# A change to a kernel

A Trainium2 kernel in Tile. Each change is traced through the code before it is run; then its result is given, and at the end why.

## The inputs

From the reference program:

~~~python
D_MODEL = 1024
BATCH = 1
SEQ = 256
DEPTH = 2
MLA_HEADS = 8
MLA_Q_RANK = 256
MLA_KV_RANK = 128
MLA_NOPE = 64
MLA_ROPE = 32
MLA_V = 64
MOBA_HEADS = 8
MOBA_HEAD_DIM = 64
MOBA_BLOCK = 256
MOBA_TOPK = 3
MOBA_Q_CHUNK = 32
RET_HEADS = 4
RET_QK_DIM = 64
RET_V_DIM = 128
RET_CHUNK = 128
RET_THETA = 10000.0
ROPE_THETA = 500000.0
PARTIAL_ROPE_DIV = 4
ATTN_Q_BLOCK = 128
D_FF = 4 * D_MODEL
NORM_EPS = 1e-6
GN_EPS = 1e-5
NEG_INF = -1e30
MOBA_W = MOBA_HEADS * MOBA_HEAD_DIM
RET_QK_W = RET_HEADS * RET_QK_DIM
RET_V_W = RET_HEADS * RET_V_DIM
MLA_OUT_W = MLA_HEADS * MLA_V
IN_SPLIT_SIZES = (MLA_Q_RANK, MLA_KV_RANK, MLA_ROPE,
                  MOBA_W, MOBA_W, MOBA_W,
                  RET_QK_W, RET_QK_W, RET_V_W, RET_V_W,
                  D_MODEL, D_MODEL, D_MODEL)
IN_COLS = sum(IN_SPLIT_SIZES)
IN_SPLIT_IDX = tuple(int(i) for i in np.cumsum(IN_SPLIT_SIZES)[:-1])
GRID_W = 64
PLE_DIM = 256
EPS = 1e-6
GLA_HEADS = 4
GLA_DK = 128
GLA_DV = 256
def setup_inputs(seed=0):
    out = dict(first_inputs(seed))
    for name, value in second_inputs(seed + 1).items():
        if name != "x":
            out[name + "_2"] = value
    return out
def setup_inputs(seed=0):
    import zlib
    import numpy as np
    out = dict(_drawn_inputs(seed))
    spreads = {}
    factors = {'mla_q_norm': 8.0,
     'mla_kv_norm': 5.047,
     'ret_gn_w': 3.911,
     'ret_gn_b': 3.734,
     'g_q_norm_2': 8.0,
     'g_k_norm_2': 8.0}
    for name, (base, spread) in spreads.items():
        noise = np.random.default_rng([zlib.crc32(name.encode()), seed]).standard_normal(out[name].shape)
        drawn = base * np.exp(spread * noise) if base else spread * noise
        out[name] = __import__('jax').numpy.asarray(drawn.astype(out[name].dtype))
    for name, factor in factors.items():
        out[name] = (out[name] * factor).astype(out[name].dtype)
    return out
~~~

## The kernel

This version passes the check below. Parts that the changes do not touch are left out, as marked.

~~~python
import math
import numpy as np
import concourse.bass as bass
import concourse.tile as tile
from concourse import mybir
F32 = mybir.dt.float32
F32R = mybir.dt.float32r
BF16 = mybir.dt.bfloat16
I32 = mybir.dt.int32
AF = mybir.ActivationFunctionType
ALU = mybir.AluOpType
AX = mybir.AxisListType
P = 128
D = 1024
NT = 2
SEQ = 256
EPS = 1e-6
RS = -0.5 * D**0.5
GN_EPS = 1e-5
NB = dict(wst=4, whi=16, wlo=16, F=10, A=8, N=6, row=3, aT=5, half=2)
NEG = -1e30
FFN = 2816
# ... lines 23 to 42 left out
NCONST = _off
def _constants():
# ... lines 45 to 55 left out
    def tables(dim, theta):
        e = (np.arange(0, dim, 2, dtype=f) / f(dim)).astype(f)
        inv = f(1.0) / np.power(np.float64(theta), e.astype(np.float64)).astype(f)
        ang = np.arange(SEQ, dtype=f)[:, None] * inv[None, :]
        return np.cos(ang), np.sin(ang)
# ... lines 61 to 88 left out
        self.feed, self.key, self.w, self.K, self.cols, self.k0, self.per = feed, key, w, K, cols, k0, per
        self.width = sum(n for _, n in cols)
# ... lines 91 to 103 left out
        self.chunk, self.f, self.K = chunk, f, chunk.K
# ... lines 105 to 109 left out
class _Feed:
# ... lines 111 to 121 left out
    def load_next(self):
        if self.to_load:
            c, k = self.to_load.pop()
            self.loaded.append(self.net.load(c.w, c.k0 + k, min(c.per, c.K - k), c.cols))
# ... lines 126 to 134 left out
    def pump(self):
        if self.to_split and self.free >= 2:
            self.split_next()
    def settle(self):
        self.free, self.freed = self.free + self.freed, 0
class _Net:
# ... lines 141 to 147 left out
        self.sp = pool("small")
        self.ps = pool("psum", space=bass.MemoryType.PSUM)
# ... lines 150 to 155 left out
    def nm(self, s):
        self.n += 1
        return f"{self.part}_{s}_{self.n}"
    def page(self, shape, dt=F32, name="pg"):
        tag = name if name in NB else self.stream
        return self.ap.tile(shape, dt, tag=tag, name=self.nm(name), bufs=NB[tag])
    def small(self, shape, name="sm"):
        return self.sp.tile(shape, F32, tag="sm" + self.stream, name=self.nm(name), bufs=16)
    def acc(self, name="acc"):
        return self.ps.tile([P, 512], F32, tag="acc", name=self.nm(name), bufs=3)
    def psum(self, tag, shape=(P, 512)):
        return self.ps.tile(list(shape), F32, tag=tag, name=self.nm(tag), bufs={"s": 2, "tr": 2, "o": 1}[tag])
    def load(self, w, k0, nk, cols):
        w3 = w.rearrange("(k p) n -> p k n", p=P)
        st = self.wp.tile([P, nk, sum(n for _, n in cols)], F32, tag="wst", name=self.nm("wst"), bufs=NB["wst"])
        o = 0
        for c0, n in cols:
# ... lines 173 to 182 left out
    def behind(self, ins):
        traced = self.tc.nc.cur_bb.bb.instructions
        end = len(traced)
# ... lines 186 to 192 stand in the diff
            end = start
    def split_w(self, st):
        nc, was = self.nc, self.stream
        self.stream = "W"
        nk, width = st.shape[1:]
        pieces = [(slice(k, k + max(1, nk // 2)), slice(0, width)) for k in range(0, nk, max(1, nk // 2))]
        if width > 512:
            pieces = [(slice(0, 1), slice(c, c + 512)) for c in range(0, width, 512)]
        ops = [[] for _ in range(nk)]
        for ks, cs in pieces:
            x = st[:, ks, cs]
# ... lines 204 to 211 left out
    def chunk(self, w, K, cols, k0=0):
        return self.feed.take((w.tensor.name, w.offset, K, tuple(cols), k0))
    def mm(self, ps, lhs, ws, start=True, stop=True, piece=0):
        nc = self.nc
        n = len(lhs)
        for k in range(n):
            xh, xl = lhs[k]
            wh, wl = ws[k][piece]
            nc.tensor.matmul(ps, xh, wh, start=start and k == 0, stop=False)
            nc.tensor.matmul(ps, xh, wl, start=False, stop=False)
            nc.tensor.matmul(ps, xl, wh, start=False, stop=stop and k == n - 1)
            ws.read(k)
            if k % 2 or n == 1:
                self.feed.pump()
        self.feed.settle()
    def chunk_w(self, w, K, c0, width=256, k0=0):
# ... lines 228 to 240 left out
    def sum_w(self, y, ps, scale=1.0):
# ... lines 242 to 250 left out
    def split_T(self, src, hl, t, scale=1.0):
        nc = self.nc
        o = 0
        for hi, lo in hl:
            m = hi.shape[1]
            tr = self.psum("tr")
            for j in range(m):
                nc.tensor.transpose(tr[:, j * P : (j + 1) * P], src[:, o + j * P : o + (j + 1) * P], self.ident)
            o += m * P
            x = tr[:, : m * P].rearrange("p (k i) -> p k i", k=m)
            nc.scalar.activation(hi[:, :, t], x, AF.Copy, scale=scale)
            if scale == 1.0:
                nc.vector.tensor_tensor(lo[:, :, t], x, hi[:, :, t].bitcast(F32), op=ALU.subtract)
            else:
                nc.vector.scalar_tensor_tensor(lo[:, :, t], x, scale, hi[:, :, t].bitcast(F32), op0=ALU.mult, op1=ALU.subtract)
    def aT(self, nk=8):
        res = []
        for k in range(0, nk, 4):
            m = min(4, nk - k)
            x = self.ap.tile([P, m, 2, NT, P], F32R, tag="aT", name=self.nm("aT"), bufs=NB["aT"])
            res.append(_Parts(x))
        return res
# ... lines 273 to 286 stand in the diff
        nc.gpsimd.tensor_tensor(r0, m, self.mhalf[:, :n], op=ALU.pow)
        b = self.small([P, n])
        if n == 1:
            nc.vector.scalar_tensor_tensor(b, r0, m, r0, op0=ALU.mult, op1=ALU.mult)
        else:
            nc.vector.tensor_tensor(b, r0, r0, op=ALU.mult)
            nc.vector.tensor_tensor(b, b, m, op=ALU.mult)
        r = self.small([P, n])
        nc.vector.scalar_tensor_tensor(r, b, -3.0, r0, op0=ALU.add, op1=ALU.mult)
        return r
    def mean_eps(self, ss, width):
        n = ss.shape[-1]
        m = self.small([P, n])
        self.nc.gpsimd.tensor_scalar(m, ss, 1.0 / width, EPS, op0=ALU.mult, op1=ALU.add)
        return m
    def square(self, x, acc):
        n = x.shape[-1]
        j = self.ap.tile([P, 512], BF16, tag="junk", name=self.nm("junk"), bufs=1)
        self.nc.scalar.activation(j[:, :n], x, AF.Square, accum_out=acc)
    def sumsq(self, halves, eps=EPS):
        ss = self.small([P, 2])
        for i, x in enumerate(halves):
            self.square(x, ss[:, i : i + 1])
        m = self.small([P, 1])
        self.nc.vector.tensor_scalar(m, ss[:, 0:1], ss[:, 1:2], D * eps, op0=ALU.add, op1=ALU.add)
# ... lines 312 to 326 stand in the diff
            if rows:
                r = self.rstd(self.halves(x))
            for n in range(2):
# ... lines 330 to 340 stand in the diff
            self.part, self.stream = part, stream
            next(gen, None)
            self.part, self.stream = was
        return run
    def later(self, f, *args):
# ... lines 346 to 362 stand in the diff
        for t in range(NT):
            nk = t + 1
            per = 4 // nk
            rs = self.small([P, 8])
            o = self.psum("o")
            pts = []
            for h0 in range(0, 8, per):
                s = self.psum("s")
# ... lines 371 to 382 left out
                p3 = p.rearrange("p (h k) -> p h k", h=per)
# ... lines 384 to 389 left out
                self.copy(pt.rearrange("p a b -> p (a b)"), tr)
                for j in range(per):
                    for kt in range(nk):
                        nc.tensor.matmul(o[:, (h0 + j) * 64 : (h0 + j + 1) * 64], pt[:, j * nk + kt], v_of(kt, h0 + j), start=kt == 0, stop=kt == nk - 1)
            ri = self.small([P, 8])
# ... lines 395 to 398 left out
        return outs
    def branch_ks(self, outs):
        hl = self.aT(4)
# ... lines 402 to 408 stand in the diff
            wg = self.chunk(w_gate, 8, [(g0 + n * 512, 512)])
            ths = []
            for t in range(NT):
# ... lines 412 to 418 stand in the diff
            for t in range(NT):
                pb = self.acc()
                self.mm(pb, ok[t], wb)
                late()
                late = lambda: None
                step2()
                th = ths[t]
                if first:
                    m = self.page([P, 512])
                    merged.append(m)
                    nc.vector.scalar_tensor_tensor(m, th, 1.0, pb, op0=ALU.add, op1=ALU.mult)
                else:
                    m = merged[n * NT + t]
                    nc.vector.scalar_tensor_tensor(th, th, 1.0, pb, op0=ALU.add, op1=ALU.mult)
                    nc.vector.tensor_tensor(m, m, th, op=ALU.add)
                if last is not None:
                    late = self.later(self.split_T, m, last[n : n + 1], t, 0.5)
        return late
    def split(self, x, hi, lo, scale=1.0):
        nc = self.nc
        x4 = x.rearrange("p (k t i) -> p k t i", t=NT, i=P)
        nc.scalar.activation(hi, x4, AF.Copy, scale=scale)
        if scale == 1.0:
            nc.vector.tensor_tensor(lo, x4, hi.bitcast(F32), op=ALU.subtract)
        else:
            nc.vector.scalar_tensor_tensor(lo, x4, scale, hi.bitcast(F32), op0=ALU.mult, op1=ALU.subtract)
    def setup(self, consts):
        nc = self.nc
        self.mhalf = self.cp.tile([P, 16], F32, name="mhalf")
        nc.gpsimd.memset(self.mhalf, -0.5)
# ... lines 449 to 462 stand in the diff
            s = slice(h * 512, h * 512 + 512)
            self.nc.sync.dma_start(self.X[t][:, s], self.a["x"][0, t * P : (t + 1) * P, s])
    def tables(self):
# ... lines 466 to 472 stand in the diff
        self.neg_b = self.cp.tile([P, P], BF16, name="neg_b")
        nc.vector.tensor_copy(self.neg_b, self.cst["neg"])
    def block_consts(self, block, first, last):
        if block == self.block:
            return
# ... lines 478 to 484 stand in the diff
        w = c.shape[-1] // 2
        return c[:, t * w : (t + 1) * w]
    def weights1(self, l):
        a = self.a
# ... lines 489 to 498 stand in the diff
                yield x(w_in, c0 + n * 512)
                yield x(a[wb][l], n * 512, K=4)
        for n in range(2):
            yield x(a["w_out"][l], n * 512)
        up, dn = a["w_mlp_up"][l], lambda c: (a["w_mlp_down"][l], 4, [(0, 1024)], c * 4, 1, 2 * NT)
        yield x(up, 0)
        for c in range(1, 8):
            for i in range(2):
                yield up, 8, [(c * 512 + i * 256, 256)], 0, 4, 2
            if c < 7:
                yield dn(c - 1)
        yield dn(6)
        yield dn(7)
    def weights2(self, l):
        a = self.a
        w_in, x = a["w_in_2"][l], lambda w, c0, n=512, K=8: (w, K, [(c0, n)], 0, 2, NT)
# ... lines 515 to 521 left out
        for c0 in (2048, 2560, 4128, 3104, 3616):
            yield x(w_in, c0)
        for c0, wb in ((4640, "w_o_gla_2"), (5664, "w_o_attn_2")):
# ... lines 525 to 533 left out
        for c in range(2, NC):
            yield f(up, c * 256)
            yield f(up, FFN + c * 256)
            if c < NC - 1:
                yield dn(c - 2)
        for c in range(NC - 3, NC):
            yield dn(c)
        for n in range(2):
            yield x(a["w_ple_proj_2"][l], n * 512, K=2)
        for n in range(2):
            yield x(a["w_ple_gate_2"][l], n * 512)
    def layer1(self, l, hl, after, second=lambda: None):
        nc, a = self.nc, self.a
        w_in = a["w_in"][l]
# ... lines 548 to 608 stand in the diff
                self.copy(k[:, :, :64], p3[:, :, :64], "s")
                nc.vector.tensor_copy(k[:, :, 64:], kpe[t][:, None, :].to_broadcast([P, 4, 32]))
                if n == 0:
                    v = self.page([P, 8, 64])
                    v_sb[t].append(v)
# ... lines 614 to 623 stand in the diff
            for quad in src:
                tr = self.psum("tr")
                for j in range(4):
                    nc.tensor.transpose(tr[:96, j * P : (j + 1) * P], quad[:, j], self.ident)
                T = self.page([96, 4, P])
                self.copy(T.rearrange("p a b -> p (a b)"), tr[:96])
# ... lines 630 to 633 left out
        o = self.soft_causal(
# ... lines 635 to 638 left out
            "mla",
        )
        o_mla = self.branch_ks(o)
        self.part, self.stream = "retin", "F"
        self.block_consts("1", "decay", "decay")
        gnw = self.bcast(a["ret_gn_w"], l, 512)
        gnb = self.bcast(a["ret_gn_b"], l, 512)
        rqk, rv = [], []
        w = self.chunk(w_in, 8, [(1952, 512)])
        for t in range(NT):
# ... lines 649 to 662 stand in the diff
        for t in range(NT):
# ... lines 664 to 670 stand in the diff
        def parity_T(src):
            tr = self.psum("tr")
            n = src.shape[-1] // P
            for j in range(n):
                nc.tensor.transpose(tr[:, j * P : (j + 1) * P], src[:, j * P : (j + 1) * P], self.ident)
            return tr
        def padded(tr, c0, n):
# ... lines 678 to 681 left out
            self.copy(E[:64].rearrange("p a b -> p (a b)"), tr[:64, c0 : c0 + n * P], "s")
# ... lines 683 to 685 left out
        for t in range(NT):
            tr = parity_T(mo[0][t].rearrange("p h d -> p (h d)"))
            T = self.page([P, 4, P])
# ... lines 689 to 698 left out
        o_moba = self.branch_ks(o)
        def retention(hl):
            rqT, rkT = [], []
            for t in range(NT):
                tr = parity_T(rqk[t])
                T = self.page([P, 2, P])
# ... lines 705 to 709 left out
            for h in range(4):
# ... lines 711 to 713 left out
                pg = self.page([P, 384])
# ... lines 715 to 720 left out
            for t in range(NT):
# ... lines 722 to 729 left out
                mv = self.small([P, 4, 2])
                for h in range(4):
                    st = self.small([P, 6])
                    nc.vector.bn_stats(st, o[:, h * P : (h + 1) * P])
                    nc.vector.bn_aggr(mv[:, h], st)
                m = self.small([P, 4])
                nc.gpsimd.tensor_scalar(m, mv[:, :, 1], GN_EPS, None, op0=ALU.add)
                r = self.rsqrt(m, 4)
                y = self.page([P, 512])
                for h in range(4):
                    sl = slice(h * P, (h + 1) * P)
# ... lines 741 to 747 stand in the diff
                self.split_T(outs[t], hl, t)
                yield
        hl = self.aT(4)
        o_ret = [self.ks(hl, t) for t in range(NT)]
# ... lines 752 to 762 stand in the diff
        ws = [self.chunk(a["w_out"][l], 8, [(n * 512, 512)]) for n in range(2)]
        r2 = []
        for t in range(NT):
            for n in range(2):
                ps = self.acc()
                self.mm(ps, mk[t], ws[n])
                if (t, n) == (0, 0):
                    late()
                s = slice(n * 512, n * 512 + 512)
                nc.vector.tensor_tensor(self.X[t][:, s], self.X[t][:, s], ps, op=ALU.add)
            fill(t)
            m = self.sumsq(self.halves(self.X[t]))
# ... lines 775 to 779 left out
        xk = [self.ks(hl, t) for t in range(NT)]
        xw = self.kw(hl)
        w_up, w_dn = a["w_mlp_up"][l], a["w_mlp_down"][l]
        dn = [[self.acc(), self.acc()], [self.acc(), self.psum("o")]]
        NC = 8
        def relu2(ps):
            y = self.page([P, 512])
            nc.scalar.activation(y, ps, AF.Relu)
            nc.vector.scalar_tensor_tensor(y, ps, 0.0, y, op0=ALU.max, op1=ALU.mult)
            return y
        def up_s(cs):
            ws = [self.chunk(w_up, 8, [(c * 512, 512)]) for c in cs]
            hls = [self.aT(4) for c in cs]
            for t in range(NT):
# ... lines 794 to 800 stand in the diff
            hi, lo = hl[0]
            for i in range(2):
                w = self.chunk_w(w_up, 8, c * 512 + i * 256)
                y = self.page([P, 512])
# ... lines 805 to 810 stand in the diff
            return hl
        def down(cs, hls, done=None):
            ws = [self.chunk(w_dn, 4, [(0, 1024)], k0=c * 4) for c in cs]
            for t in range(NT):
                for n in range(2):
                    for c, hl, w in zip(cs, hls, ws):
                        self.mm(dn[t][n], self.ks(hl, t), w, start=c == 0, stop=c == NC - 1, piece=n)
                if done:
                    done(t)
        def done(t):
            for n in range(2):
# ... lines 822 to 827 stand in the diff
            if c < NC - 1:
                down([c - 1], [hls.pop(c - 1)])
        down([NC - 2, NC - 1], [hls[NC - 2], hls[NC - 1]], done)
    def final_norm(self, g, t):
        x = self.X[t]
        r = self.small([P, 1])
        self.nc.gpsimd.tensor_scalar(r, self.rstd(self.halves(x)), RS, None, op0=ALU.mult)
        for n in range(2):
            s = slice(n * 512, n * 512 + 512)
            self.nc.vector.scalar_tensor_tensor(x[:, s], x[:, s], r, g[:, s], op0=ALU.mult, op1=ALU.mult)
    def add_normed(self, t, halves, g, eps=EPS):
# ... lines 839 to 841 left out
        for n in range(2):
            y = self.page([P, 512])
            nc.vector.scalar_tensor_tensor(y, halves[n], RS, g[:, n * 512 : n * 512 + 512], op0=ALU.mult, op1=ALU.mult)
            ys.append(y)
        for n in range(2):
            s = slice(n * 512, n * 512 + 512)
            nc.vector.scalar_tensor_tensor(self.X[t][:, s], ys[n], r, self.X[t][:, s], op0=ALU.mult, op1=ALU.add)
    def layer2(self, l, hl, after, second=lambda: None):
        nc, a = self.nc, self.a
        w_in = a["w_in_2"][l]
        self.part, self.stream = "norm2", "N"
        if not self.cst:
            self.tables()
# ... lines 855 to 861 stand in the diff
        for d in range(2):
            w = self.page([P, 512], name="row")
# ... lines 864 to 867 left out
        raT = self.ap.tile([P, SEQ], F32, tag="raT", name=self.nm("raT"), bufs=1)
        nc.gpsimd.memset(raT, 0.0)
        nc.gpsimd.memset(raT[32:33], 1.0)
        xk = [self.ks(hl, t) for t in range(NT)]
# ... lines 872 to 875 left out
        ws = [self.chunk(w_in, 8, [(1024 + n * 512, 512)]) for n in range(2)]
        for t, n in ((0, 0), (0, 1), (1, 0), (1, 1)):
# ... lines 878 to 885 left out
            pg = self.page([P, 512])
# ... lines 887 to 901 left out
        one = self.small([P, 1])
# ... lines 903 to 911 left out
        for hp in range(2):
            for i in range(2):
                w = self.chunk_w(w_in, 8, i * 512 + hp * 256)
                pg = self.page([P, 512])
# ... lines 916 to 921 left out
        for hp in range(2):
            qf, kf = qks[hp]
            qd, ki, km, q2, k2 = [], [], [], [], []
            for d in range(2):
# ... lines 926 to 928 left out
                if d == 0:
                    nc.vector.tensor_tensor_scan(cf, self.cst["scan"], y, 0.0, ALU.mult, ALU.add)
                    last = cum[:, :, 63:64]
                else:
                    nc.vector.tensor_tensor_scan(cf[:, ::-1], self.cst["scan"], y[:, ::-1], 0.0, ALU.mult, ALU.add)
                    last = cum[:, :, 0:1]
# ... lines 935 to 994 left out
        for n in range(2):
            w = self.chunk(w_in, 8, [(2048 + n * 512, 512)])
            for t in range(NT):
                ps = self.acc()
                self.mm(ps, xk[t], w)
                pg = self.page([P, 512])
                nc.scalar.activation(pg, ps, AF.Tanh, scale=0.5)
                nc.vector.scalar_tensor_tensor(pg, pg, 1.0, ps, op0=ALU.add, op1=ALU.mult)
                p3 = pg.rearrange("p (h d) -> p h d", h=2)
                nc.vector.scalar_tensor_tensor(p3, p3, -0.25, ggla[:, None, :].to_broadcast([P, 2, 256]), op0=ALU.mult, op1=ALU.mult)
                sg[t].append(pg)
        def gla_out(hl):
            for t in range(NT):
                for hp in range(2):
# ... lines 1009 to 1013 left out
                    ss = self.small([P, 2])
# ... lines 1015 to 1023 left out
        hl = self.aT()
# ... lines 1025 to 1030 left out
        for i in range(2):
# ... lines 1032 to 1034 left out
            neg = self.ap.tile([P, 128], F32, tag="neg", name=self.nm("neg"), bufs=1)
            nc.vector.tensor_scalar(neg, gn, -1.0, None, op0=ALU.mult)
            CS = self.ap.tile([P, 2, 2, 128], F32, tag="axial", name=self.nm("axial"), bufs=2)
# ... lines 1038 to 1044 left out
        def axial(x, heads, t, tab):
# ... lines 1046 to 1050 left out
            b4 = b.rearrange("p h (a u d) -> p h a u d", a=2, u=2)
# ... lines 1052 to 1058 left out
        late = lambda: None
        av = []
        for t in range(NT):
# ... lines 1062 to 1065 left out
            ss = self.small([P, 2])
# ... lines 1067 to 1076 left out
            late = self.later(lambda y, hi, lo: self.split_T(y, [(hi, lo)], 0), axial(kn, 2, t, tabs[1]).rearrange("p h d -> p (h d)"), *(x[:, :, t] for x in akT))
        qT, rq = [[], []], [[], []]
# ... lines 1079 to 1137 left out
        for n in range(2):
            w = self.chunk(w_in, 8, [(3104 + n * 512, 512)])
            for t in range(NT):
# ... lines 1141 to 1144 left out
                ss = self.small([P, 4])
# ... lines 1146 to 1151 left out
                T = [(self.page([P, 4, 1, P], F32R), self.page([P, 4, 1, P], F32R))]
                late = self.later(self.split_T, y.rearrange("p h d -> p (h d)"), T, 0)
                qT[n].append(self.ks(T, 0))
        self.part, self.stream = "gatea", "N"
        def step():
            late()
            attn()
        merged = []
# ... lines 1160 to 1162 left out
        hl = self.aT()
        late = self.gated(w_in, 5664, xk, a["w_o_attn_2"][l], aT, merged, False, hl)
# ... lines 1165 to 1167 left out
        hl, fill = self.norm_of(a["g_ffn_pre_2"], l)
        ws = [self.chunk(a["w_out_2"][l], 8, [(n * 512, 512)]) for n in range(2)]
        for t in range(NT):
            pss = []
            for n in range(2):
                ps = self.acc()
                self.mm(ps, mk[t], ws[n])
                if (t, n) == (0, 0):
                    late()
                pss.append(ps)
            self.add_normed(t, pss, g)
            fill(t)
        self.part, self.stream = "ffn", "N"
# ... lines 1181 to 1187 stand in the diff
        xk = [self.ks(hl, t) for t in range(NT)]
        xw = self.kw(hl)
        w_up, w_dn = a["w_ffn_in_2"][l], a["w_ffn_out_2"][l]
        dn = [[self.acc(), self.acc()], [self.acc(), self.psum("o")]]
        NC = FFN // 256
        def swiglu(y, gate, up):
            nc.scalar.activation(y, gate, AF.Tanh, scale=0.5)
            nc.vector.scalar_tensor_tensor(y, y, 1.0, gate, op0=ALU.add, op1=ALU.mult)
            nc.vector.scalar_tensor_tensor(y, y, 0.5, up, op0=ALU.mult, op1=ALU.mult)
        def up_s(cs):
            ws = [self.chunk(w_up, 8, [(c * 256, 256), (FFN + c * 256, 256)]) for c in cs]
            hls = [self.aT(2) for c in cs]
            for t in range(NT):
                for hl, w in zip(hls, ws):
                    ps = self.psum("s")
# ... lines 1203 to 1209 stand in the diff
            wg = self.chunk_w(w_up, 8, c * 256)
            wu = self.chunk_w(w_up, 8, FFN + c * 256)
            y = self.page([P, 512])
            g = self.page([P, 512])
            u = self.page([P, 512])
            for f in range(2):
# ... lines 1216 to 1221 stand in the diff
            return hl
        def down(cs, hls, done=None):
            ws = [self.chunk(w_dn, 2, [(0, 1024)], k0=c * 2) for c in cs]
            for t in range(NT):
                for n in range(2):
                    for c, hl, w in zip(cs, hls, ws):
# ... lines 1228 to 1233 stand in the diff
            hls[c] = up_w(c)
            if c - 2 < NC - tail:
                down([c - 2], [hls.pop(c - 2)])
        g = self.bcast(a["g_ffn_post_2"], l, D)
        hx = self.aT()
        emb = [[], []]
        def project():
            for n in range(2):
                w = self.chunk(a["w_ple_proj_2"][l], 2, [(n * 512, 512)])
                for t in range(NT):
                    ps = self.psum("s")
                    self.mm(ps, pk[t], w)
# ... lines 1246 to 1258 left out
        ws = [self.chunk(a["w_ple_gate_2"][l], 8, [(n * 512, 512)]) for n in range(2)]
        for t in range(NT):
            for n in range(2):
                ps = self.acc()
                self.mm(ps, hk[t], ws[n])
                th = self.page([P, 512])
                nc.scalar.activation(th, ps, AF.Tanh, scale=0.5)
                nc.vector.scalar_tensor_tensor(emb[t][n], th, 1.0, emb[t][n], op0=ALU.add, op1=ALU.mult)
            self.add_normed(t, emb[t], g2, eps=4 * EPS)
            after(t)
def net(tc, out, consts, blocks="1122", **a):
    from contextlib import ExitStack
    with ExitStack() as ctx:
        n = _Net(tc, ctx, a)
        n.setup(consts)
        n.warm_up()
# ... lines 1275 to 1304 stand in the diff
                    made["next"][1](t)
                else:
                    for h in range(2):
                        s = slice(h * 512, h * 512 + 512)
                        tc.nc.sync.dma_start(out[0, t * P : (t + 1) * P, s], n.X[t][:, s])
            l = seen[b]
            seen[b] += 1
            (n.layer1 if b == "1" else n.layer2)(l, hl, after, *([second] if i == 0 else []))
            if nxt:
                hl = made["next"][0]
# ... lines 1315 to 1321 left out
def kernel(**inputs):
# ... lines 1323 to 1326 left out
    for name in _INS:
        v = np.ascontiguousarray(inputs[name])
        arrays[f"in_{name}_dram"] = v
        args[name] = nc.dram_tensor(f"in_{name}_dram", v.shape, mybir.dt.from_np(v.dtype), kind="ExternalInput").ap()
    arrays["in_consts_dram"] = _constants()
    consts = nc.dram_tensor("in_consts_dram", (P, NCONST), F32, kind="ExternalInput").ap()
# ... lines 1333 to 1337 left out
~~~

## The check

Each version is built for the chip and then run in the instruction-level simulator with its race detector on. The run must end, and the outputs must be finite and agree with the reference within bounds. A version can fail by a data race, a semaphore race, a deadlock, NaN or inf, wrong values, a read of memory that it has not written, or a refusal by the build. The simulator fills memory that was never written with NaN and refuses most reads of bytes that still belong to an earlier tile. Tile gives a tile its slot at its first write; tiles of one tag take their slots in the order in which the code first writes them, while other ready work may be reordered; a deadlock over slots is found when the kernel is built. The race detector takes semaphore waits and drains, with what follows from them, as order. Queue order serves between TensorE's matmuls and transposes, except in the row-tile case below; on another engine it does not order a compute instruction's write after an earlier compute instruction's read, whatever the distance. It also counts as data races, when nothing orders them, two engines on one PSUM bank and 32-partition quadrant, reads included; two matmuls from different row tiles of one tiling mode into one bank and quadrant; and two Pool instructions in which different Q7 cores both read or both write the same 16 partitions, the cores being counted from each operand's start partition. A wait on an engine's compute instruction covers its earlier compute instructions. Most reads of SBUF or PSUM bytes last written under another tensor's name are refused, padding included.

## Change 1, to the kernel above

~~~diff
--- before.py
+++ after.py
@@ -186,7 +186,7 @@
         for start, stream in reversed(self.marks):
             if stream in "NF":
                 for i in reversed(traced[start:end]):
-                    if i.engine == ins.ins.engine:
+                    if i.engine == ins.ins.engine and i.name != ins.ins.name:
                         dep = mybir.DependencyInfo(mybir.DependencyClass.NoSync, mybir.DependencyReason.DATA)
                         self.tc.add_manual_dep(ins.ins, i.name, dep, reason="weights")
                         return
@@ -273,14 +273,14 @@
     @staticmethod
     def ks(hl, t):
         return [(hi[:, j, t], lo[:, j, t]) for hi, lo in hl for j in range(hi.shape[1])]
-    def copy(self, out, in_, eng=None):
+    def copy(self, out, in_, eng=None, scale=1.0):
         if eng is None:
             self.flip ^= 1
             eng = "v" if self.flip else "s"
         if eng == "v":
             self.nc.vector.tensor_copy(out, in_)
         else:
-            self.nc.scalar.activation(out, in_, AF.Copy)
+            self.nc.scalar.activation(out, in_, AF.Copy, scale=scale)
     def rsqrt(self, m, n):
         nc = self.nc
         r0 = self.small([P, n])
@@ -312,15 +312,19 @@
         return m
     def rstd(self, halves, eps=EPS):
         return self.rsqrt(self.sumsq(halves, eps), 1)
-    def bcast(self, ap2, row, width):
+    def fetch(self, out, in_, queued=True):
+        ins = self.q.dma_start(out, in_)
+        if queued:
+            self.behind(ins)
+    def bcast(self, ap2, row, width, queued=True):
         g = self.ap.tile([P, width], F32, tag="g", name=self.nm("g"), bufs=2) if width == D else self.page([P, width], name="row")
-        self.q.dma_start(g, bass.AP(tensor=ap2.tensor, offset=ap2.offset + row * width, ap=[[0, P], [1, width]]))
+        self.fetch(g, bass.AP(tensor=ap2.tensor, offset=ap2.offset + row * width, ap=[[0, P], [1, width]]), queued)
         return g
     def halves(self, x):
         return [x[:, :512], x[:, 512:]]
-    def norm_of(self, ap2, row, rows=True):
+    def norm_of(self, ap2, row, rows=True, first=False, queued=True):
         nc = self.nc
-        g = self.bcast(ap2, row, D)
+        g = self.spread(ap2, row) if first else self.halves(self.bcast(ap2, row, D, queued))
         hl = self.aT()
         def fill(t):
             x = self.X[t]
@@ -330,11 +334,33 @@
                 y = self.page([P, 512])
                 s = slice(n * 512, n * 512 + 512)
                 if rows:
-                    nc.vector.scalar_tensor_tensor(y, x[:, s], r, g[:, s], op0=ALU.mult, op1=ALU.mult)
+                    nc.vector.scalar_tensor_tensor(y, x[:, s], r, g[n], op0=ALU.mult, op1=ALU.mult)
                 else:
-                    nc.vector.tensor_tensor(y, x[:, s], g[:, s], op=ALU.mult)
+                    nc.vector.tensor_tensor(y, x[:, s], g[n], op=ALU.mult)
                 self.split_T(y, hl[n : n + 1], t, RS if rows else 1.0)
         return hl, fill
+    def spread(self, ap2, row):
+        nc = self.nc
+        one = self.ap.tile([1, P], F32, tag="neg", name=self.nm("one"), bufs=1)
+        nc.gpsimd.memset(one, 1.0)
+        res = []
+        for n in range(2):
+            s = slice(n * 512, n * 512 + 512)
+            g = self.page([1, 512], name="row")
+            nc.scalar.dma_start(g, ap2[row : row + 1, s])
+            ps = self.psum("s")
+            nc.tensor.matmul(ps, one, g, start=True, stop=True)
+            res.append(ps)
+        return res
+    def row_factors(self, t):
+        nc = self.nc
+        x = self.sp.tile([P, 3], F32, tag="rows", name=self.nm("rows"), bufs=2)
+        m, r, r2 = x[:, 0:1], x[:, 1:2], x[:, 2:3]
+        nc.gpsimd.tensor_scalar(m, self.sumsq(self.halves(self.X[t])), 1.0 / D, None, op0=ALU.mult)
+        q = self.rsqrt(m, 1)
+        nc.gpsimd.tensor_scalar(r, q, -0.5, None, op0=ALU.mult)
+        nc.gpsimd.tensor_scalar(r2, q, -0.25, None, op0=ALU.mult)
+        return m, r, r2
     def steps(self, part, stream, gen):
         def run():
             was = self.part, self.stream
@@ -346,17 +372,23 @@
         def g():
             yield f(*args)
         return self.steps(self.part, self.stream, g())
-    def rope(self, out, x, c, s, h, w):
+    def rope(self, out, x, tab, h, w):
         nc = self.nc
         half = w // 2
+        c, s = tab
         cb = c[:, None, :].to_broadcast([P, h, w])
         sb = s[:, None, :].rearrange("p a (u d) -> p a u d", u=2).to_broadcast([P, h, 2, half])
         a = self.page([P, h, w])
         b = self.page([P, h, w])
+        xs = x.rearrange("p h (u d) -> p h u d", u=2)[:, :, ::-1, :]
+        b4 = b.rearrange("p h (u d) -> p h u d", u=2)
         nc.vector.tensor_tensor(a, x, cb, op=ALU.mult)
-        xs = x.rearrange("p h (u d) -> p h u d", u=2)[:, :, ::-1, :]
-        nc.vector.tensor_tensor(b.rearrange("p h (u d) -> p h u d", u=2), xs, sb, op=ALU.mult)
+        nc.vector.tensor_tensor(b4, xs, sb, op=ALU.mult)
         nc.vector.tensor_tensor(out, a, b, op=ALU.add)
+    def scaled(self, x, c, s, r):
+        for i, y in enumerate((c, s)):
+            self.nc.gpsimd.tensor_scalar(x[:, i], y, r, None, op0=ALU.mult)
+        return x[:, 0], x[:, 1]
     def soft_causal(self, q_of, k_of, v_of, scale, name):
         nc = self.nc
         outs = []
@@ -402,7 +434,7 @@
         for t in range(NT):
             self.split_T(outs[t], hl, t)
         return [self.ks(hl, t) for t in range(NT)]
-    def gated(self, w_gate, g0, xk, w_b, ok, merged, first, last=None, step=lambda: None, step2=lambda: None):
+    def gated(self, w_gate, g0, xk, w_b, ok, merged, first, last=None, step=lambda: None, step2=lambda: None, half=(0.5, 0.5)):
         nc = self.nc
         late = lambda: None
         for n in range(2):
@@ -412,7 +444,7 @@
                 pg = self.acc()
                 self.mm(pg, xk[t], wg)
                 th = self.page([P, 512])
-                nc.scalar.activation(th, pg, AF.Tanh, scale=0.5)
+                nc.scalar.activation(th, pg, AF.Tanh, scale=half[t])
                 ths.append(th)
                 step()
             wb = self.chunk(w_b, len(ok[0]), [(n * 512, 512)])
@@ -449,14 +481,16 @@
         self.X = [self.cp.tile([P, D], F32, name=f"X{t}") for t in range(NT)]
         self.load_x(0)
         self.ident = self.cp.tile([P, P], F32, name="ident")
-        nc.scalar.dma_start(self.ident, consts[:, :P])
         self.consts = consts
         self.cst = {}
     def warm_up(self):
-        z = self.ap.tile([P, 512], BF16, tag="junk", name=self.nm("zeros"), bufs=1)
+        self.nc.scalar.dma_start(self.ident, self.consts[:, :P])
+        z = self.page([P, 512], BF16, name="row")
         self.nc.vector.memset(z, 0.0)
+        j = self.small([P, 1])
+        self.nc.scalar.activation(j, z[:, :1], AF.Square)
         ps = self.psum("o")
-        for i in range(18):
+        for i in range(14):
             self.nc.tensor.matmul(ps, z[:, :P], z, start=True, stop=True)
     def load_x(self, t):
         for h in range(2):
@@ -466,7 +500,7 @@
         nc = self.nc
         o0, o1 = _C["neg"][0], _C["decay"][0]
         c = self.cp.tile([P, o1 - o0], F32, name="consts")
-        nc.sync.dma_start(c, self.consts[:, o0:o1])
+        self.fetch(c, self.consts[:, o0:o1])
         self.cst = {n: c[:, o - o0 : o - o0 + w] for n, (o, w) in _C.items() if o0 <= o < o1}
         self.ident_b = self.cp.tile([P, P], BF16, name="ident_b")
         nc.vector.tensor_copy(self.ident_b, self.ident)
@@ -478,7 +512,7 @@
         self.block = block
         o0, o1 = _C[first][0], _C[last][0] + _C[last][1]
         c = self.cp.tile([P, o1 - o0], F32, tag="blk", name=self.nm("blk"), bufs=1)
-        self.q.dma_start(c, self.consts[:, o0:o1])
+        self.fetch(c, self.consts[:, o0:o1])
         self.cst.update({n: c[:, o - o0 : o - o0 + w] for n, (o, w) in _C.items() if o0 <= o < o1})
     def tab(self, name, t):
         c = self.cst[name]
@@ -489,10 +523,11 @@
         w_in, x = a["w_in"][l], lambda w, c0, n=512, K=8: (w, K, [(c0, n)], 0, 2, NT)
         yield x(w_in, 0, 416)
         yield x(w_in, 416)
+        yield x(w_in, 928)
         for h0 in (0, 4):
             yield x(a["mla_w_q_up"][l], h0 * 96, 384, 2)
         yield a["mla_w_kv_up"][l], 1, [(0, 1024)], 0, 1, 2 * NT
-        for c0 in (928, 1440, 1952, 2464, 2976):
+        for c0 in (1440, 1952, 2464, 2976):
             yield x(w_in, c0)
         for c0, wb in ((3488, "w_branch_mla"), (4512, "w_branch_moba"), (5536, "w_branch_ret")):
             for n in range(2):
@@ -548,61 +583,83 @@
         xk = [self.ks(hl, t) for t in range(NT)]
         xw = self.kw(hl)
         self.part, self.stream = "mlain", "F"
+        w = self.chunk(w_in, 8, [(0, 416)])
+        wm = [self.chunk(w_in, 8, [(416 + i * 512, 512)]) for i in range(2)]
         second()
-        w = self.chunk(w_in, 8, [(0, 416)])
+        if not self.cst:
+            self.tables()
+        gq = self.page([P, 512], name="row")
+        for ap2, o, w_ in ((a["mla_q_norm"], 0, 256), (a["mla_kv_norm"], 256, 128)):
+            self.fetch(gq[:, o : o + w_], bass.AP(tensor=ap2.tensor, offset=ap2.offset + l * w_, ap=[[0, P], [1, w_]]))
+        self.rows = [self.row_factors(t) for t in range(NT)]
+        rr = [r[1] for r in self.rows]
+        half = [r[2] for r in self.rows]
+        rt = [self.ap.tile([P, 512], F32, tag="axial", name=self.nm("rt"), bufs=2) for t in range(NT)]
+        def tab(name, t):
+            o, n = {"mla": (0, 32), "moba": (64, 16), "ret": (128, 64)}[name]
+            x = rt[t][:, o : o + 2 * n].rearrange("p (i d) -> p i d", i=2)
+            return self.scaled(x, self.tab(name + "_c", t), self.tab(name + "_s", t), rr[t])
         mo = [[], [], []]
+        lat, kpe = [[], []], []
+        lates = []
+        def latent(t):
+            ps = self.acc()
+            self.mm(ps[:, :416], xk[t], w)
+            ss = self.small([P, 2])
+            self.square(ps[:, :256], ss[:, 0:1])
+            self.square(ps[:, 256:384], ss[:, 1:2])
+            e = self.small([P, 1])
+            nc.gpsimd.tensor_scalar(e, self.rows[t][0], EPS, None, op0=ALU.mult)
+            m = self.small([P, 2])
+            nc.gpsimd.tensor_scalar(m[:, 0:1], ss[:, 0:1], 1.0 / 256, e, op0=ALU.mult, op1=ALU.add)
+            nc.gpsimd.tensor_scalar(m[:, 1:2], ss[:, 1:2], 1.0 / 128, e, op0=ALU.mult, op1=ALU.add)
+            f = self.rsqrt(m, 2)
+            y = self.page([P, 384])
+            nc.vector.scalar_tensor_tensor(y[:, :256], ps[:, :256], f[:, 0:1], gq[:, :256], op0=ALU.mult, op1=ALU.mult)
+            nc.vector.scalar_tensor_tensor(y[:, 256:], ps[:, 256:384], f[:, 1:2], gq[:, 256:384], op0=ALU.mult, op1=ALU.mult)
+            kp = self.ap.tile([P, 32], F32, tag="kpe", name=self.nm("kpe"), bufs=2)
+            self.rope(kp[:, None, :], ps[:, None, 384:416], tab("mla", t), 1, 32)
+            kpe.append(kp)
+            def turn():
+                hl = [(self.page([P, 3, 1, P], F32R), self.page([P, 3, 1, P], F32R))]
+                self.split_T(y, hl, 0, -0.5)
+                lat[t] += self.ks(hl, 0)
+            lates.append(self.later(turn))
         def moba_in(i, t, w):
             ps = self.acc()
             self.mm(ps, xk[t], w)
             pg = self.page([P, 8, 64])
             p3 = ps.rearrange("p (h d) -> p h d", h=8)
             if i < 2:
-                self.copy(pg[:, :, 16:], p3[:, :, 16:], "s")
-                self.rope(pg[:, :, :16], p3[:, :, :16], self.tab("moba_c", t), self.tab("moba_s", t), 8, 16)
+                self.copy(pg[:, :, 16:], p3[:, :, 16:], "s", rr[t])
+                self.rope(pg[:, :, :16], p3[:, :, :16], mtab[t], 8, 16)
             else:
-                self.copy(pg, p3, "s")
+                self.copy(pg, p3, "s", rr[t])
             mo[i].append(pg)
-        wq = self.chunk(w_in, 8, [(416, 512)])
-        if not self.cst:
-            self.tables()
-        gq = self.page([P, 512], name="row")
-        for ap2, o, w_ in ((a["mla_q_norm"], 0, 256), (a["mla_kv_norm"], 256, 128)):
-            self.q.dma_start(gq[:, o : o + w_], bass.AP(tensor=ap2.tensor, offset=ap2.offset + l * w_, ap=[[0, P], [1, w_]]))
-        lat, kpe = [], []
-        for t in range(NT):
-            ps = self.acc()
-            self.mm(ps[:, :416], xk[t], w)
-            ss = self.small([P, 2])
-            self.square(ps[:, :256], ss[:, 0:1])
-            self.square(ps[:, 256:384], ss[:, 1:2])
-            rq = self.rsqrt(self.mean_eps(ss[:, 0:1], 256), 1)
-            rkv = self.rsqrt(self.mean_eps(ss[:, 1:2], 128), 1)
-            y = self.page([P, 384])
-            nc.vector.scalar_tensor_tensor(y[:, :256], ps[:, :256], rq, gq[:, :256], op0=ALU.mult, op1=ALU.mult)
-            nc.vector.scalar_tensor_tensor(y[:, 256:], ps[:, 256:384], rkv, gq[:, 256:384], op0=ALU.mult, op1=ALU.mult)
-            kp = self.ap.tile([P, 32], F32, tag="kpe", name=self.nm("kpe"), bufs=2)
-            self.rope(kp[:, None, :], ps[:, None, 384:416], self.tab("mla_c", t), self.tab("mla_s", t), 1, 32)
-            kpe.append(kp)
-            hl = [(self.page([P, 3, 1, P], F32R), self.page([P, 3, 1, P], F32R))]
-            self.split_T(y, hl, 0, -0.5)
-            lat.append(self.ks(hl, 0))
-            moba_in(0, t, wq)
+        for t in range(NT):
+            latent(t)
+        mtab = [tab("moba", t) for t in range(NT)]
+        for t in range(NT):
+            moba_in(0, t, wm[0])
+            lates.pop(0)()
+        for t in range(NT):
+            moba_in(1, t, wm[1])
         q_sb = [[], []]
         for h0, nh in ((0, 4), (4, 4)):
             w = self.chunk(a["mla_w_q_up"][l], 2, [(h0 * 96, nh * 96)])
             for t in range(NT):
-                ps = self.acc()
+                ps = self.psum("s") if t else self.acc()
                 self.mm(ps[:, : nh * 96], lat[t][:2], w)
                 q = self.page([P, nh, 96])
                 p3 = ps[:, : nh * 96].rearrange("p (h d) -> p h d", h=nh)
                 self.copy(q[:, :, :64], p3[:, :, :64], "s")
-                self.rope(q[:, :, 64:], p3[:, :, 64:], self.tab("mla_c", t), self.tab("mla_s", t), nh, 32)
+                self.rope(q[:, :, 64:], p3[:, :, 64:], (self.tab("mla_c", t), self.tab("mla_s", t)), nh, 32)
                 q_sb[t].append(q)
         w = self.chunk(a["mla_w_kv_up"][l], 1, [(0, 1024)], k0=0)
         k_sb, v_sb = [[], []], [[], []]
         for t in range(NT):
             for n in range(2):
-                ps = self.acc()
+                ps = self.psum("s") if n else self.acc()
                 self.mm(ps, lat[t][2:], w, piece=n)
                 p3 = ps.rearrange("p (h d) -> p h d", h=4)
                 k = self.page([P, 4, 96])
@@ -614,10 +671,9 @@
                 self.copy(v[:, n * 4 : n * 4 + 4], p3[:, :, 64:], "v")
                 k_sb[t].append(k)
         self.part, self.stream = "mobain", "F"
-        for i in (1, 2):
-            w = self.chunk(w_in, 8, [(416 + i * 512, 512)])
-            for t in range(NT):
-                moba_in(i, t, w)
+        w = self.chunk(w_in, 8, [(1440, 512)])
+        for t in range(NT):
+            moba_in(2, t, w)
         self.part, self.stream = "mla", "A"
         def heads_T(src):
             out = []
@@ -649,14 +705,14 @@
             ps = self.acc()
             self.mm(ps, xk[t], w)
             pg = self.page([P, 8, 64])
-            self.rope(pg, ps.rearrange("p (h d) -> p h d", h=8), self.tab("ret_c", t), self.tab("ret_s", t), 8, 64)
+            self.rope(pg, ps.rearrange("p (h d) -> p h d", h=8), tab("ret", t), 8, 64)
             rqk.append(pg.rearrange("p h d -> p (h d)"))
         w = self.chunk(w_in, 8, [(2464, 512)])
         for t in range(NT):
             ps = self.acc()
             self.mm(ps, xk[t], w)
             pg = self.page([P, 512])
-            self.copy(pg, ps, "s")
+            self.copy(pg, ps, "s", rr[t])
             rv.append(pg)
         w = self.chunk(w_in, 8, [(2976, 512)])
         sgr = []
@@ -664,7 +720,7 @@
             ps = self.acc()
             self.mm(ps, xk[t], w)
             th = self.page([P, 512])
-            nc.scalar.activation(th, ps, AF.Tanh, scale=0.5)
+            nc.scalar.activation(th, ps, AF.Tanh, scale=half[t])
             nc.vector.scalar_tensor_tensor(th, th, 1.0, ps, op0=ALU.add, op1=ALU.mult)
             sgr.append(th)
         self.part, self.stream = "moba", "A"
@@ -741,7 +797,7 @@
                     nc.vector.tensor_scalar(y[:, sl], o[:, sl], mv[:, h, 0:1], r[:, h : h + 1], op0=ALU.subtract, op1=ALU.mult)
                 nc.vector.tensor_tensor(y, y, gnw, op=ALU.mult)
                 nc.vector.scalar_tensor_tensor(y, y, -0.5, gnb, op0=ALU.mult, op1=ALU.add)
-                nc.vector.scalar_tensor_tensor(y, y, 0.5, sgr[t], op0=ALU.mult, op1=ALU.mult)
+                nc.vector.scalar_tensor_tensor(y, y, half[t], sgr[t], op0=ALU.mult, op1=ALU.mult)
                 outs.append(y)
                 yield
             for t in range(NT):
@@ -752,11 +808,11 @@
         step = self.steps("ret", "A", retention(hl))
         self.part, self.stream = "gate1", "N"
         merged = []
-        self.gated(w_in, 3488, xk, a["w_branch_mla"][l], o_mla, merged, True, step=step)
+        self.gated(w_in, 3488, xk, a["w_branch_mla"][l], o_mla, merged, True, step=step, half=half)
         self.part, self.stream = "gate2", "N"
-        self.gated(w_in, 4512, xk, a["w_branch_moba"][l], o_moba, merged, False, step=step)
+        self.gated(w_in, 4512, xk, a["w_branch_moba"][l], o_moba, merged, False, step=step, half=half)
         hl = self.aT()
-        late = self.gated(w_in, 5536, xk, a["w_branch_ret"][l], o_ret, merged, False, hl)
+        late = self.gated(w_in, 5536, xk, a["w_branch_ret"][l], o_ret, merged, False, hl, half=half)
         self.part, self.stream = "out1", "N"
         mk = [self.ks(hl, t) for t in range(NT)]
         hl, fill = self.norm_of(a["mlp_norm"], l, rows=False)
@@ -794,7 +850,11 @@
                 for hl, w in zip(hls, ws):
                     ps = self.psum("s")
                     self.mm(ps, xk[t], w)
-                    self.split_T(relu2(ps), hl, t)
+                    turn = self.later(self.split_T, relu2(ps), hl, t)
+                    if t:
+                        lates.append(turn)
+                    else:
+                        turn()
             return hls
         def up_w(c):
             hl = self.aT(4)
@@ -805,6 +865,8 @@
                 for f in range(2):
                     ps = self.psum(("s", "tr")[f])
                     self.mm_w(ps, w[f], xw)
+                    while lates:
+                        lates.pop(0)()
                     self.sum_w(y[:, f * SEQ : (f + 1) * SEQ], ps)
                 nc.vector.scalar_tensor_tensor(y, y, 0.0, y, op0=ALU.max, op1=ALU.mult)
                 self.split(y, hi[:, i * 2 : i * 2 + 2], lo[:, i * 2 : i * 2 + 2])
@@ -822,6 +884,7 @@
                 s = slice(n * 512, n * 512 + 512)
                 nc.vector.scalar_tensor_tensor(self.X[t][:, s], dn[t][n], r2[t], self.X[t][:, s], op0=ALU.mult, op1=ALU.add)
             after(t)
+        lates = []
         hls = dict(enumerate(up_s([0])))
         for c in range(1, NC):
             hls[c] = up_w(c)
@@ -855,7 +918,7 @@
         self.block_consts("2", "upper", "ax_s")
         gains = self.page([P, 512], name="row")
         for ap2, o, w in ((a["g_gla_out_2"], 0, 256), (a["g_q_norm_2"], 256, 128), (a["g_k_norm_2"], 384, 128)):
-            self.q.dma_start(gains[:, o : o + w], bass.AP(tensor=ap2.tensor, offset=ap2.offset + l * w, ap=[[0, P], [1, w]]))
+            self.fetch(gains[:, o : o + w], bass.AP(tensor=ap2.tensor, offset=ap2.offset + l * w, ap=[[0, P], [1, w]]))
         ggla = gains[:, :256]
         gqk = gains[:, 256:].rearrange("p (i d) -> p i d", i=2)
         wa = []
@@ -1181,7 +1244,7 @@
         pk = []
         for t in range(NT):
             p = self.page([P, 256], name="F")
-            self.q.dma_start(p, a["p_2"][l, 0, t * P : (t + 1) * P, :])
+            self.fetch(p, a["p_2"][l, 0, t * P : (t + 1) * P, :])
             phl = [(self.page([P, 2, 1, P], F32R, name="F"), self.page([P, 2, 1, P], F32R, name="F"))]
             self.split_T(p, phl, 0)
             pk.append(self.ks(phl, 0))
@@ -1203,7 +1266,9 @@
                     self.mm(ps, xk[t], w)
                     y = self.page([P, 256])
                     swiglu(y, ps[:, :256], ps[:, 256:])
-                    self.split_T(y, hl, t)
+                    lates.append(self.later(self.split_T, y, hl, t))
+                    if len(lates) > 1:
+                        lates.pop(0)()
             return hls
         def up_w(c):
             hl = self.aT(2)
@@ -1216,6 +1281,8 @@
                 for z, w, tag in ((g, wg[f], "s"), (u, wu[f], "tr")):
                     ps = self.psum(tag)
                     self.mm_w(ps, w, xw)
+                    while lates:
+                        lates.pop(0)()
                     self.sum_w(z[:, f * SEQ : (f + 1) * SEQ], ps)
             swiglu(y, g, u)
             self.split(y, *hl[0])
@@ -1228,6 +1295,7 @@
                         self.mm(dn[t][n], self.ks(hl, t), w, start=c == 0, stop=c == NC - 1, piece=n)
                 if done:
                     done(t)
+        lates = []
         hls = dict(enumerate(up_s([0, 1])))
         tail = 3
         for c in range(2, NC):
@@ -1275,30 +1343,32 @@
         seen = {"1": 0, "2": 0}
         pre = {"1": a["attn_norm"], "2": a["g_mix_pre_2"]}
         n.part = "norm1"
-        hl, fill = n.norm_of(pre[blocks[0]], 0)
+        hl, fill = n.norm_of(pre[blocks[0]], 0, blocks[0] == "2", True)
         specs, at = [], dict(seen)
         for b in blocks:
             specs += (n.weights1 if b == "1" else n.weights2)(at[b])
             at[b] += 1
         n.feed = _Feed(n, specs)
-        for i in range(NB["wst"]):
+        n.feed.load_next()
+        n.load_x(1)
+        for i in range(1, NB["wst"]):
             n.feed.load_next()
-        with tc.high_priority():
-            fill(0)
+        fill(0)
         def second():
-            n.load_x(1)
-            for i in range(NB["wst"]):
+            for i in range(2):
                 n.feed.pump()
             fill(1)
+            for i in range(2):
+                n.feed.pump()
         for i, b in enumerate(blocks):
             nxt = blocks[i + 1 : i + 2]
             made = {}
             def after(t):
                 if t == 0:
                     if b == "1" and nxt == "2":
-                        made["final"] = n.bcast(a["final_norm"], 0, D)
+                        made["final"] = n.bcast(a["final_norm"], 0, D, False)
                     if nxt:
-                        made["next"] = n.norm_of(pre[nxt], seen[nxt])
+                        made["next"] = n.norm_of(pre[nxt], seen[nxt], nxt == "2", queued=False)
                 if "final" in made:
                     n.final_norm(made["final"], t)
                 if nxt:
~~~

### Trace

1. The hunks, in diff order.
   - `behind`: skips the instruction itself when it looks for an earlier one.
   - `copy`: gains `scale`.
   - `fetch`, `bcast`, `norm_of`: DMAs on `self.q` go through `behind` unless `queued=False`; `g` becomes a list of two halves.
   - `spread`: tag "neg" `[1,P]`, two "row" pages `[1,512]`, two PSUM "s" banks held for `fill`.
   - `row_factors`: tag "rows", 2 bufs.
   - `rope`, `scaled`: a table pair; scaled tables sit in tag "axial".
   - `gated`: `half[t]` as the Tanh scale.
   - `setup`, `warm_up`: ident DMA moved; zeros move from "junk" to "row".
   - `weights1`: the 928 chunk comes third.
   - `layer1`: `latent`, deferred `turn`, `moba_in` for i=0 and 1 before the q up-projection; q and kv use "s" on alternate trips; mo[2] stays later.
   - Both MLPs: `split_T` deferred through `lates`.
   - `net`: `rows` only for block 2, `load_x(1)` earlier, `high_priority` dropped.

2. Is the row-factor arithmetic right? `rsqrt` returns (b-3)*r0, which is -2/sqrt(m). `row_factors` has m = mean+eps, r = -0.5q = 1/sqrt(m), r2 = 0.5/sqrt(m). In `latent`, `e = EPS*m` gives p/sqrt(mean p² + eps·m), equal to the normalised r·p; the -0.5 comes from `split_T(y, hl, 0, -0.5)`. The values agree. A later layer 1 also gets `rows=False` through `nxt == "2"`, and `self.X` is not updated before `w_out`. Closed.

3. Is `spread` legal, and are its bytes written? `one` is memset by Pool in SBUF and `g` arrives by DMA. The matmul reads both with K=1, and 512 fp32 columns fill one bank, within the Trainium skill's page on PSUM. `fill` reads X from SBUF and g[n] from PSUM, one PSUM tensor input, which that page allows on VectorE. The two "s" banks are held until `fill(1)` in `second()`, and the next "s" use is the q up-projection after it. Banks: 3+2+2+1 = 8. "row" holds z, g, g in 3 slots; `gq` reuses z's after the warm-up. Closed.

4. Does the feed order match? Chunks are taken as 0, 416, 928, q_up twice, kv, 1440, 1952; `weights1` yields the same. How many weight tiles a take holds is in left-out lines, so nothing is concluded there.

5. Scaled tables: "mla" takes columns 0–63, "moba" 64–95, "ret" 128–255 of a 512-column tile. They are disjoint, and each is written by Pool before the ropes that read it. The `scaled` operands are SBUF. Tag "axial" keeps its 2-slot size of 2 KiB. Closed.

6. Do the pages of stream "F" still fit? `NB` gives `F=10`, and `page` uses the stream as tag. From `latent` on, the first writes in order are:
   - latent(0): y0, rope a, b. latent(1): y1, a, b.
   - moba_in(0,0): pg, a, b; turn 0: hi0, lo0, after which y0 is free.
   - moba_in(0,1): pg, a, b; turn 1: hi1, lo1, after which y1 is free.
   - moba_in(1,0): pg, a, b. moba_in(1,1): pg, a, b.

   At that last trip the live pages are mo[0] 2, hi/lo 4, mo[1][0], pg, a, b = 10. It just fits. After it 8 remain: four mo pages and four latent pages.

7. The next trip is q for h0=0, t=0: `q = self.page([P, nh, 96])`, then rope's `a` and `b`. q is the 9th live page, a the 10th, and `b4`'s write needs an 11th. Can anything be released first?
   - q and a: `nc.vector.tensor_tensor(out, a, b, op=ALU.add)` reads b, so a stays. q's transpose reads that output.

8. Can a mo page be released? `parity_T(mo[0][t]...)` and the moba consumers take `psum("tr")` after the mla `heads_T` calls. Tiles of one tag are first written in code order, so these tr tiles come after those of q and k. The q ones need the stuck rope. The mo pages stay.

9. Can a latent page be released by running the kv matmuls early? hi0 and lo0 are read by q(0,0), q(4,0), kv(0,0) and kv(0,1).
   - kv(0,1) uses "s" (`self.psum("s") if n`). The "s" order is q(0,t1), q(4,t1), kv(0,1), with 2 slots, so kv(0,1) needs q(0,t1)'s bank freed. That needs page q01, which follows b in the "F" order.
   - hi1 and lo1 are read by kv(1,0), an "acc" tile. The order is q(0,t0), q(4,t0), kv(0,0), kv(1,0), with 3 slots. The fourth needs the bank of q(0,t0), whose reader `tensor_tensor(b4, xs, sb)` is the stuck write.

   All eight stay.

10. Did the former code exceed the same constant? It held mo[0] 2, latents 4, and q, a, b: 9 at this trip. q pages can then leave through `heads_T` into tag "A" while later "F" writes wait, so the next trips stay within 10. The constant 10 is consistent with that code; the two mo[1] pages written early make the difference.

11. The remaining places, briefly. The deferred `split_T` closures in the MLPs hold one or two extra pages of "N", and each is popped before the following `sum_w`. `copy` with a `[P,1]` scale is an ACTIVATE pointer operand, which the Trainium skill's page on ScalarE describes. The `behind` dependency is NoSync, on an earlier instruction of the same engine.

12. Weighing: steps 7 to 9 give a cycle on slots that does not depend on the schedule: b waits for an "F" page, and every holder waits on b directly or through the in-order "s", "acc" and "tr" tiles. No other fault was found that would be met earlier. The forecast is a slot deadlock, found when the kernel is built, in the first layer-1 block at the first q rope.

Verdict before the run: it deadlocks (chance of passing: 10 in 100).

### Result

The version deadlocked.

~~~text
DeadlockException: Deadlock detected!
Tile norm2_raT_3729_14275 (needed by I-14276, InstMemset from kernel.py::932) is waiting for a slot of tag 'raT' of pool 'acts' (bufs=1); all of that tag's slots are held by norm2_raT_2351_9131.
Tile mlain_pg_178_634 (needed by I-636, InstTensorTensor from kernel.py::386) is waiting for a slot of tag 'F' of pool 'acts' (bufs=10); all of that tag's slots are held by mlain_pg_129_455, mlain_pg_132_462, mlain_pg_133_463, mlain_pg_136_495, mlain_pg_139_502, mlain_pg_140_503, mlain_pg_163_575, mlain_pg_167_607, mlain_pg_176_631, mlain_pg_177_633.
Tile mlain_wst_184_653 (needed by I-654, InstDMACopy from kernel.py::173) is waiting for a slot of tag 'wst' of pool 'weights' (bufs=4); all of that tag's slots are held by mlain_wst_152_541, mlain_wst_157_557, mlain_wst_162_573, mlain_wst_175_629.
Tile mlain_s_214_729 (needed by I-730, InstMatmult from kernel.py::220) is waiting for a slot of tag 's' of pool 'psum' (bufs=2); all of that tag's slots are held by mlain_s_179_638, mlain_s_197_686.
Tile mlain_acc_221_747 (needed by I-748, InstMatmult from kernel.py::220) is waiting for a slot of tag 'acc' of pool 'psum' (bufs=3); all of that tag's slots are held by mlain_acc_170_614, mlain_acc_188_662, mlain_acc_206_710.
If the tiles on a line above must be live at the same time, raise bufs= for their tag or give some of them another tag.
  line 1404, in kernel: with tile.TileContext(nc) as tc:
~~~

## Trying a fix

Step 7 found it: `mlain_pg_178_634`, written by I-636 at rope's `b`, is the eleventh "F" page, and the ten holders are step 7's eight pages, q (176) and a (177). The "wst", "s", "acc" and "raT" lines follow. Two pages can leave "F"; "N" is idle until gate1.

~~~diff
--- before.py
+++ after.py
@@ -629,5 +629,5 @@
             ps = self.acc()
             self.mm(ps, xk[t], w)
-            pg = self.page([P, 8, 64])
+            pg = self.page([P, 8, 64], name="N" if i == 1 else "pg")
             p3 = ps.rearrange("p (h d) -> p h d", h=8)
             if i < 2:
~~~

The q ropes again start from six held "F" pages, as before the change. Both mo[1] pages fit "N" slots of the same 2 KiB and are read before gate1 writes its first "N" page, so no later page is needed to free them. No space is added. The left-out moba lines, and a value fault or a race behind the deadlock, are the remaining risk. Chance of passing: 73 in 100.

The patched version passed the check.

The run confirms that taking the two mo[1] pages out of "F" ends the slot deadlock; the patched version was not run on a chip. The patch cures the fault and adds no wait inside "F", and the early `moba_in(1, ...)` stays. It gives up some freedom: those pages take two of six "N" slots until their readers, in left-out lines, are done. `F=11` was not run.

## Why change 1 failed

The rule that decides it is that tiles of one tag take slots in code order; it comes from the statement of the check, and the message is consistent with it. Before the change the `mo[1]` pages were first written after the q and kv loops, so the first q rope started from six held "F" pages and its three more made nine.

That the `raT` and `wst` lines follow from this stall is likely, not shown.

On a chip. The build stops while the instructions are being ordered, so no program exists and nothing reaches a chip.

The trace in hindsight. The cause is the right one. Steps 6 to 9 decided it, and the message bears out their recount.

Step 8's order of `tr` tiles and step 10's claim that q pages leave through `heads_T` rest partly on left-out lines, as does step 11 on `behind`. The result settles the doubt whether the scheduler could free a latent or `mo` page early: it could not. No second fault was named, none showed in the run, and the patched version keeps the changes that steps 2, 3, 5 and 11 closed, with the feed order of step 4.

To carry over. When a projection is moved earlier in a Tile kernel, list the pages of its tag that are live at each later first write, temporaries included, against `bufs`. Then ask whether any holder's last reader can run without the waiting tile, following the other tags' first-write order too.
